# A change to a kernel

A Trainium2 kernel in raw Bass. Each change is traced through the code before it is run; then its result is given, and at the end why.

## The inputs

From the reference program:

~~~python
D_MODEL = 1024
BATCH = 1
SEQ = 1024
DEPTH = 2
GRID_W = 64
D_GROUP = 256
N_GROUPS = 4
D_MIX = N_GROUPS * D_GROUP
HEAD_DIM = 64
CONV_A_WIDTH = 31
CONV_B_WIDTH = 3
SWA_Q_HEADS = D_GROUP // HEAD_DIM
SWA_KV_HEADS = 2
SWA_WINDOW = 128
SWA_BLOCK = 128
NA_HEADS = D_GROUP // HEAD_DIM
NA_KH_MAX = 8
NA_KW = 16
ROPE_THETA = 10000.0
EPS = 1e-6
NEG_INF = -1e30
SPLIT_SIZES = (
    D_GROUP, D_GROUP, D_GROUP,
    D_GROUP, D_GROUP, D_GROUP, D_GROUP,
    SWA_Q_HEADS * HEAD_DIM, SWA_KV_HEADS * HEAD_DIM,
    SWA_KV_HEADS * HEAD_DIM, D_GROUP,
    NA_HEADS * HEAD_DIM, NA_HEADS * HEAD_DIM,
    NA_HEADS * HEAD_DIM, D_GROUP,
)
D_IN = sum(SPLIT_SIZES)
RET_HEADS = 4
RET_QK_DIM = 64
RET_V_DIM = 128
RET_CHUNK = 128
DIFF_HEADS = 4
DIFF_HEAD_DIM = 64
DIFF_V_DIM = 2 * DIFF_HEAD_DIM
Q_BLOCK = 128
FFN_HIDDEN = ((int(math.ceil(8 * D_MODEL / 3)) + 255) // 256) * 256
NORM_EPS = 1e-6
RET_Q_W = RET_HEADS * RET_QK_DIM
RET_V_W = RET_HEADS * RET_V_DIM
def setup_inputs(seed=0):
    out = dict(first_inputs(seed))
    for name, value in second_inputs(seed + 1).items():
        if name != "x":
            out[name + "_2"] = value
    return out
def setup_inputs(seed=0):
    import zlib
    import numpy as np
    out = dict(_drawn_inputs(seed))
    spreads = {}
    factors = {'conv_a_b': 2.81,
     'ln_a_b': 5.202,
     'swa_sink': 8.0,
     'na_rpb': 5.578,
     'ret_norm_2': 5.15,
     'diff_norm_2': 3.987,
     'ffn_norm_2': 2.963,
     'final_norm_2': 2.85}
    for name, (base, spread) in spreads.items():
        noise = np.random.default_rng([zlib.crc32(name.encode()), seed]).standard_normal(out[name].shape)
        drawn = base * np.exp(spread * noise) if base else spread * noise
        out[name] = __import__('jax').numpy.asarray(drawn.astype(out[name].dtype))
    for name, factor in factors.items():
        out[name] = (out[name] * factor).astype(out[name].dtype)
    return out
~~~

## The kernel

This version passes the check below. Parts that the changes do not touch are left out, as marked.

~~~python
from contextlib import ExitStack
import numpy as np
import concourse.bass as bass
from concourse import mybir
F32 = mybir.dt.float32
F32R = mybir.dt.float32r
I32 = mybir.dt.int32
ALU = mybir.AluOpType
ACT = mybir.ActivationFunctionType
P = 128
S = 1024
HALF = 512
D = 1024
KC = D // P
NB = S // P
# ... lines 16 to 18 left out
HD = 64
# ... lines 20 to 24 left out
GRID_W, KH, KW = 64, 8, 16
ROWS = S // GRID_W
ND = 2 * KH - 1
SKEW = 2 * GRID_W
BEFORE = (28, 24)
# ... lines 30 to 36 left out
C_CAW, C_CAB, C_LNG, C_LNB, C_CBW, C_SINK, C_POST = 8, 70, 72, 74, 76, 82, 86
# ... lines 38 to 47 left out
def tiles_of_round(kind, n):
    if kind == "gqa":
        return range(max(0, n - 1), min(NB, n + 2))
    if kind == "na":
        if 2 <= n <= NB - 3:
            return range(n - 2, n + 3)
        return range(0, 4) if n < 2 else range(NB - 4, NB)
    return range(0, n + 1)
def groups_of(tiles):
    tiles = list(tiles)
# ... lines 58 to 62 left out
def attention_counts(kind):
    groups = sum(4 * len(groups_of(tiles_of_round(kind, n))) for n in range(NB))
# ... lines 65 to 73 left out
def products_done(stack, i):
    first = BEFORE[stack]
# ... lines 76 to 82 left out
def heads_step(kind, n):
    return 4 * n + (9 if kind == "dif" else 7)
# ... lines 85 to 88 left out
    def __init__(self, handle, per, before=0, between=0):
        self.handle, self.per, self.before, self.between = handle, per, before, between
    def at(self, stack, l, n):
        base = self.before + (DEPTH * self.per[0] + self.between if stack else 0)
        return l * self.per[stack] + (base + n)
# ... lines 94 to 99 left out
        self.engine, self.handle, self.n = engine, handle, 0
# ... lines 101 to 114 left out
RING = ((8, 9, 10, 11, 16, 17, 18), (0, 1, 3, 5, 2, 4, 6))
W_HI = {"A22": (0, 0), "A11": (0, 1), "A12": (1, 0), "S1": (2, 0), "S3": (2, 1), "S2": (3, 0), "S4": (3, 1)}
W_LO = {"A22": (4, 0), "A11": (4, 1), "A12": (1, 1), "S1": (5, 0), "S3": (5, 1), "S2": (6, 0), "S4": (6, 1)}
G_SLOT, T_SLOT, U_SLOTS = 48, 49, (51, 52)
# ... lines 119 to 141 left out
def half_of(tile, slots, i):
    return tile[:, slots[i // 2], i % 2 * HALF:(i % 2 + 1) * HALF]
def build(nc, x_in, w_in, w_ffn, par_in, lam_in, rpb_in, c_ident, c_rope, c_gqa, c_na, c_ret, c_alibi, out):
    ctx = ExitStack()
    with ctx:
# ... lines 147 to 161 left out
        st = sb("st", [P, SLOTS, S])
        rfac = sb("rfac", [P, S])
        half = sb("half", [P, HALF])
# ... lines 165 to 182 left out
        bias_rows = nc.dram_tensor("bias_rows", (DEPTH, P, 4 * ND, GRID_W), F32, kind="Internal").ap()
# ... lines 184 to 188 left out
        esink, ssq, comb, factor = (small[:, 72 + 4 * i:76 + 4 * i] for i in range(4))
        prior = small[:, 88:96]
        token_factor = small[:, 104:112]
        ps = ctx.enter_context(nc.psum_tensor("ps", [P, 8, HALF], F32))
        sems = {}
        def signal(name, one=0, two=0, before=0, between=0):
            s = Signal(ctx.enter_context(nc.semaphore(name)), (one, two), before, between)
            sems[name] = s
            return s
# ... lines 198 to 258 left out
        ag, an, ad = (attention_counts(k) for k in ("gqa", "na", "dif"))
        both = {k: ag[k] + an[k] for k in ag}
        scored = signal("scored", both["pieces"], ad["pieces"])
        biased = signal("biased", both["pieces"], ad["pieces"])
        expd = signal("expd", both["maps"], ad["maps"])
        mixed = signal("mixed", 0, ad["units"])
        turned = signal("turned", both["groups"], ad["groups"])
        turned_out = signal("turned_out", both["groups"], ad["groups"])
        weighted = signal("weighted", both["rounds"], ad["rounds"])
        sink_ready = signal("sink_ready", ag["rounds"])
        sink_exp = signal("sink_exp", ag["rounds"])
        raw_heads = signal("raw_heads", 0, ad["rounds"])
        head_sq = signal("head_sq", 0, ad["rounds"])
# ... lines 272 to 277 stand in the diff
        r_decayed = signal("r_decayed", 0, NB)
        r_summed = signal("r_summed", 0, NB)
        r_squared = signal("r_squared", 0, NB)
        r_state = signal("r_state", 0, NB - 1)
        r_headed = signal("r_headed", 0, NB)
        r_back = signal("r_back", 0, NB)
# ... lines 284 to 303 left out
        ACC, DIAG, DIAG_LN, SQ = 22, 21, 16, (18, 19)
        ACC_X, DIAG_X, FAC_X = 11, 14, 15
        def flat(tensor, first, count):
            return tensor[:, first:first + count, :].rearrange("p a n -> p (a n)")
        def exp_buffer(kind, m):
# ... lines 309 to 311 left out
            if kind == "na":
                return space_hi[:, m % 4, :]
            return space_hi[:, m % 8, :] if m % 8 < 4 else st[:, m % 4, :]
        def exp_buffers(kind):
            return 8 if kind == "dif" else 4
        def turned_buffer(kind, g):
# ... lines 318 to 324 stand in the diff
        def head_buffer(kind, n):
            if kind == "gqa":
                return half[:, (n % 2) * 2 * P:(n % 2 + 1) * 2 * P]
            if kind == "dif":
                return rfac[:, (n % 2) * HALF:(n % 2 + 1) * HALF]
            return st[:, 10, (n % 2) * HALF:(n % 2 + 1) * HALF]
# ... lines 331 to 340 left out
        def split_index(kind, n):
            return {"gqa": 1, "na": 1 + NB + 2}[kind] + n + 1
        def rv(n, t):
            return st[:, 14 + n // 2, (n % 2) * HALF + t * P:(n % 2) * HALF + (t + 1) * P]
        def state_of(n):
            return st[:, (22, 9)[n % 2], HALF:S]
# ... lines 347 to 350 left out
        def ring(tile, p, place):
            slot, h = place
            return tile[:, RING[p % 2][slot], h * HALF:(h + 1) * HALF]
# ... lines 354 to 361 left out
        def _(sp):
            def load(pair, first):
                for j in range(2):
                    if first and j:
                        sp.wait_ge(x_in_sem[3].handle, 16)
                    if not first:
# ... lines 368 to 387 left out
            for l in range(DEPTH):
# ... lines 389 to 391 left out
                for i, c in enumerate(LAST_ORDER):
# ... lines 393 to 432 left out
        def _(pool):
            def split(stack, l, pair, free=None, heads=False):
                block0 = l * W_BLOCKS[stack] + pair * 2 + (DEPTH * W_BLOCKS[0] if stack else 0)
                for j in range(2):
                    pool.wait_ge(raw_in[j].handle, block0 * 8 + 16)
                    if free:
                        pool.wait_ge(done.handle, free[j])
                    for h in range(2):
                        if heads and j:
                            pool.wait_ge(mixed.handle, mixed.at(stack, l, LATE_SPLIT + h))
                        cols = slice(h * HALF, (h + 1) * HALF)
                        pool.tensor_tensor(w_hi[:, j, cols], w_raw[:, j, cols], ones[:, 0:1].broadcast_to([P, HALF]),
# ... lines 445 to 449 left out
            def run(stack, l, first, end, rate, skip=False, heads=False):
                if not skip:
                    split(stack, l, first, [done.at(stack, l, products_done(stack, 2 * first + j - 2)) for j in range(2)],
                          heads)
                with pool.Fori(first + 1, end) as pair:
                    at = products_done(stack, 2 * first) - 2 * first * rate
                    split(stack, l, pair, [pair * (2 * rate) + done.at(stack, l, at + (j - 2) * rate) for j in range(2)])
            def part(l, b, h, count, read=None):
                j, cols = b % 2, slice(h * HALF, (h + 1) * HALF)
# ... lines 459 to 465 left out
                pool.tensor_tensor(w_hi[:, j, cols], w_raw[:, j, cols], ones[:, 0:1].broadcast_to([P, HALF]),
# ... lines 467 to 470 left out
            def around_values(l, n, r):
# ... lines 472 to 474 left out
                pool.tensor_tensor(w_hi[:, 0, :], w_raw[:, 0, :], ones[:, 0:1].broadcast_to([P, KC * P]),
# ... lines 476 to 485 left out
            def sums(l, p):
# ... lines 487 to 499 left out
                pool.tensor_tensor(s24[:, 0:HALF], s13[:, 0:HALF], a11, ALU.add).then_inc(pair_sum.handle, 1)
                pool.wait_ge(pair_sum.handle, count(2))
                pool.tensor_tensor(s24[:, HALF:S], s24[:, 0:HALF], a12, ALU.add).then_inc(pair_sum.handle, 1)
# ... lines 503 to 529 left out
            for stack in range(2):
                first, half_end = BEFORE[stack] // 2, (BEFORE[stack] + KC) // 2
                for l in range(DEPTH):
# ... lines 533 to 538 left out
                    else:
                        run(stack, l, 0, first, 1, skip=(l == 0))
                        run(stack, l, first, half_end, 2)
# ... lines 542 to 560 left out
        def _(pe):
            def product(stack, l, n, hi, lo, chunks=KC, k0=0, before_chunk=None, between=(), after_output=False,
                        read=None, reads=(), ready=(), free=None, bank=None):
# ... lines 564 to 571 left out
                pe.wait_ge(taken.handle, taken.at(stack, l, n - 1 if free is None else free))
                i, at = 0, [(2 * b + 1) * 3 * chunks // max(1, len(between)) // 2 for b in range(len(between))]
                for k in range(chunks):
# ... lines 575 to 579 left out
                    for w, parts in ((w_hi, (hi, lo)), (w_lo, (hi,))):
                        for part in parts:
# ... lines 582 to 585 left out
                            for h in range(2):
                                last = pe.matmul(ps[:, (2 * j if bank is None else bank) + h, :], w[:, w_slot, (w_k + k) * P:(w_k + k + 1) * P],
                                                 part[:, k0 + k, h * HALF:(h + 1) * HALF],
# ... lines 589 to 598 left out
            def values(l, n, bank, ready, free, read=(), between=()):
                i, at = 0, [(2 * b + 1) * KC * NB // max(1, len(between)) // 2 for b in range(len(between))]
                for k in range(KC):
# ... lines 602 to 604 left out
                    for b in range(NB):
                        if k == 0 and b % 4 == 0:
                            free(b // 4)
# ... lines 608 to 611 left out
                        tokens = slice(b * P, (b + 1) * P)
# ... lines 613 to 632 left out
            def last_product(n, hi, lo, chunks):
# ... lines 634 to 637 left out
                for h in range(2):
                    for k in range(chunks):
                        if h and k == chunks - 2:
                            rows_of_half(0)
                        for w, part in ((w_hi, hi), (w_hi, lo), (w_lo, hi)):
                            last = pe.matmul(ps[:, 2 + h, :], w[:, w_slot, k * P:(k + 1) * P],
                                             part[:, k, h * HALF:(h + 1) * HALF],
# ... lines 645 to 647 left out
            def spread(wait, diag=DIAG, to=(5, 6), half_wait=None):
# ... lines 649 to 651 left out
                for slot in (diag, DIAG_REST[diag]):
                    for h in range(2):
                        last = pe.matmul(ps[:, to[h], :], ones_r[:, :], st_r[:, slot, h * HALF:(h + 1) * HALF],
# ... lines 655 to 664 left out
            def attention(stack, l, kind, p0, g0, r0, value, width):
                maps = 2 if kind == "dif" else 1
                units = [(n, t) for n in range(NB) for t in range(4)]
                state = {"p": 0, "g": 0, "free": None, "back": None}
                where = {}
                def scores(u, i):
                    n, t = units[u]
                    if kind == "dif":
                        for piece in pieces_of(tiles_of_round(kind, n))[i:i + 1]:
                            cols = slice(piece[0] * P, (piece[-1] + 1) * P)
                            for j in range(2):
                                p, rows = state["p"], slice(HD * j, HD * (j + 1))
                                if p == 2:
                                    pe.wait_ge(taken.handle, taken.at(stack, l, 26))
                                if p >= 4:
                                    pe.wait_ge(biased.handle, biased.at(stack, l, p0 + p - 3))
                                pe.matmul(ps[:, dif_bank(p), 0:len(piece) * P], st[rows, 4 + t, n * P:(n + 1) * P],
                                          st[rows, 18 + t, cols], start=True, stop=True).then_inc(scored.handle, 1)
                                state["p"] += 1
# ... lines 684 to 697 stand in the diff
                        for q, k in ((q_hi, k_hi), (q_lo, k_hi), (q_hi, k_lo)):
                            for j in range(2):
                                rows = slice(HD * j, HD * (j + 1))
                                last = pe.matmul(ps[:, 4 + j, 0:len(piece) * P], q[rows, c, :], k[rows, cols],
                                                 start=(q is q_hi and k is k_hi), stop=(k is k_lo))
                                if k is k_lo:
                                    last.then_inc(scored.handle, 1)
                        state["p"] += 2
                def bank_6_free():
                    if state["free"]:
                        ready, count = state["free"]
                        pe.wait_ge(ready.handle, ready.at(stack, l, count))
                def turn(u, i):
                    n, t = units[u]
                    tiles = tiles_of_round(kind, n)
                    groups = groups_of(tiles)
                    if i >= len(groups):
                        return
                    g = state["g"]
                    if i == 0:
                        if kind == "dif":
                            pe.wait_ge(mixed.handle, mixed.at(stack, l, u + 1))
                        else:
                            pe.wait_ge(expd.handle, expd.at(stack, l, (0 if kind == "gqa" else ag["maps"]) + u + 1))
                    bank_6_free()
                    e = exp_buffer(kind, maps * u)
                    for b, kt in enumerate(groups[i]):
                        c = (kt - tiles[0]) * P
                        last = pe.transpose(ps[:, 6, b * P:(b + 1) * P], e[:, c:c + P], ident)
                    last.then_inc(turned.handle, 1)
                    state["free"] = (turned_out, g0 + g + 1)
                    where.setdefault(u, []).append((g, groups[i]))
                    state["g"] += 1
                def weigh(u):
# ... lines 732 to 739 stand in the diff
                            last = pe.matmul(ps[:, 7, t * width:(t + 1) * width],
# ... lines 741 to 746 stand in the diff
                    if kind == "dif":
                        bank_6_free()
                        state["free"] = (mixed_out, r0 + n + 1)
                    else:
                        pe.wait_ge(biased.handle, biased.at(stack, l, p0 + state["p"]))
                        state["back"] = r0 + n + 1
                    for c in range(4 * width // P):
                        last = pe.transpose(ps[:, 6 if kind == "dif" else 4, c * P:(c + 1) * P],
                                            head_buffer(kind, n)[:, c * P:(c + 1) * P], ident)
                    last.then_inc(back.handle, 1)
                def step(u):
                    if 3 <= u < len(units) + 3:
                        turn(u - 3, 0)
                    if u < len(units) and kind == "dif":
                        scores(u, 0)
# ... lines 762 to 776 stand in the diff
                def evacuated(n):
                    pe.wait_ge(taken.handle, taken.at(0, l, n))
                block_of(0, before_chunk=chunk_wait(0, l, -8))
                def sums():
                    pe.wait_ge(acc_ready.handle, acc_ready.at(0, l, 0))
                    row_sums(st[:, ACC, :])
# ... lines 783 to 793 left out
                steps = attention(0, l, "gqa", 0, 0, 0,
                                  lambda t, kt: st[:, 18, kt * P + HD * (t % 2):kt * P + HD * (t % 2 + 1)], HD)
                block_of(8)
                for n in range(9, 19):
                    block_of(n, between=share("gqa", steps, n - 9))
# ... lines 799 to 801 left out
                for h in range(2):
                    for c in range(2):
                        last = pe.matmul(ps[:, 4 + h, :], ones[:, :], st[:, 12 + c, h * HALF:(h + 1) * HALF],
# ... lines 805 to 810 left out
                pe.wait_ge(mixed_out.handle, mixed_out.at(0, l, NB))
# ... lines 812 to 823 left out
                steps = attention(0, l, "na", ag["pieces"], ag["groups"], NB,
                                  lambda t, kt: st[:, 21 + kt // 4, (kt % 4) * 256 + t * HD:(kt % 4) * 256 + (t + 1) * HD],
                                  HD)
                for n in range(30, 35):
                    block_of(n, chunks=4, between=share("na", steps, n - 30))
# ... lines 829 to 832 left out
            for l in range(DEPTH):
# ... lines 834 to 839 left out
                if l == 0:
                    product(1, 0, 0, in_hi, in_lo, before_chunk=chunk_wait(1, 0, -8), between=[None, None, None, sums])
                    product(1, 0, 1, in_hi, in_lo,
                            between=[None, None, None, lambda: spread(diag_ready.mid(1), to=(4, 5))])
                    product(1, 0, 2, in_hi, in_lo,
                            between=[None, lambda: spread(diag_ready.at(1, 0, 1), DIAG_X, to=(6, 7))])
# ... lines 846 to 858 left out
                product(1, l, 12, in_hi, in_lo, ready=((0, w_part, 4), (4, w_split, 13)), free=10)
                def r_scores(n):
# ... lines 861 to 867 left out
                    for t in range(4):
                        b = HD * (t % 2)
                        last = pe.matmul(ps[:, 4 + t % 2, (t // 2) * P:(t // 2 + 1) * P], st[b:b + HD, 12 + t // 2, n * P:(n + 1) * P],
                                         st[b:b + HD, 10 + t // 2, n * P:(n + 1) * P], start=True, stop=True)
                    last.then_inc(r_scored.handle, 1)
                def r_sums(n):
# ... lines 874 to 884 left out
                    if n < NB - 1:
                        for t in range(4):
                            b = HD * (t % 2)
                            last = pe.matmul(ps[b:b + HD, 5, 256 + (t // 2) * P:256 + (t // 2 + 1) * P],
                                             st[:, 22, t * HD:(t + 1) * HD], rv(n, t), start=True, stop=True)
# ... lines 890 to 897 left out
                for n in range(NB):
                    if n >= 1:
                        product(1, l, 12 + n, in_hi, in_lo, between=[lambda: r_sums(n - 1)], free=10 if n == 1 else None,
# ... lines 901 to 911 left out
                product(1, l, 24, in_hi, in_lo, chunks=4, before_chunk=chunk_wait(1, l, 0), ready=((0, w_part, 9),), free=22, bank=2)
                product(1, l, 25, in_hi, in_lo, chunks=4, free=22, bank=0)
                pe.wait_ge(taken.handle, taken.at(1, l, 24))
                steps = attention(1, l, "dif", 0, 0, 0,
                                  lambda t, kt: st[:, 10 + kt // 2, (kt % 2) * HALF + t * P:(kt % 2) * HALF + (t + 1) * P], P)
                for n in range(26, 30):
                    first, *rest = share("dif", steps, n - 26)
                    if n > 26:
                        first()
                    product(1, l, n, in_hi, in_lo, chunks=4, between=rest if n > 26 else [first] + rest, free=25 if n == 26 else n, bank=2)
                pe.wait_ge(biased.handle, biased.at(1, l, ad["pieces"]))
                product(1, l, 30, in_hi, in_lo, chunks=4, between=share("dif", steps, 4))
# ... lines 924 to 927 left out
                def pair(p):
                    d, a = banks(p)
                    b, c = gate_banks(p)
                    to = {"P1": a, "P5": 4 if p else 7, "P6": a, "P2": b, "P7": a, "P3": c, "P4": d}
# ... lines 932 to 958 left out
                    if p == 0:
                        spread(diag_ready.at(1, l, 2), to=(4, 5), half_wait=half_diag.at(1, l, 1))
# ... lines 961 to 964 left out
                for group in FFN_GROUPS:
                    parts = (Slots(hid_hi.tile, hid_hi.slots[chunk0:]), Slots(hid_lo.tile, hid_lo.slots[chunk0:]))
                    product(1, l, n, *parts, chunks=group, before_chunk=chunk_wait(1, l, chunk0, hid_lo_ready))
# ... lines 968 to 982 left out
        def _(act):
# ... lines 984 to 988 left out
            def squares(c, scale=1.0, bank=None, turn=None):
                to = st[:, ACC, :] if c == 0 else flat(ps, bank, 2) if bank else st[:, SQ[turn % 2], :]
                act.activation(to, xt[:, c, :], ACT.Square, scale=scale).then_inc(squared.handle, 1)
# ... lines 992 to 1006 left out
            def take_factor(wait, slot=None, of=slice(5, 7)):
                act.wait_ge(spread_ready.handle, wait)
                to = rfac[:, :] if slot is None else st[:, slot, :]
                act.activation(to, ps[:, of, :], ACT.Copy).then_inc(fac_ready.handle, 1)
# ... lines 1011 to 1021 left out
            def key_hi(stack, l, kind, c):
                source, hi, _ = key_parts(kind, c)
                act.activation(hi, source, ACT.Copy).then_inc(qk_hi.handle, 1)
            def query_hi(stack, l, kind, n, p0=0):
                if n >= 2:
                    act.wait_ge(scored.handle, scored.at(stack, l, p0 + pieces_before(kind, n - 1)))
                source, hi, _ = query_parts(kind, n)
                act.activation(hi, source, ACT.Copy).then_inc(qk_hi.handle, 1)
            def attention(stack, l, kind, p0, g0, r0):
                maps = 2 if kind == "dif" else 1
                units = [(n, t) for n in range(NB) for t in range(4)]
                state = {"g": 0, "p": 0}
                def exps(u, between=None):
                    n, t = units[u]
                    tiles = tiles_of_round(kind, n)
                    if maps == 2 or t % 2 == 0:
                        state["p"] += 2 * len(pieces_of(tiles))
                    for j in range(maps):
# ... lines 1040 to 1043 left out
                        act.wait_ge(biased.handle, biased.at(stack, l, p0 + state["p"] - (1 - lane)))
# ... lines 1045 to 1051 left out
                def groups(u, i):
                    n, t = units[u]
                    for group in groups_of(tiles_of_round(kind, n))[i:i + 1]:
                        g = state["g"]
                        act.wait_ge(turned.handle, turned.at(stack, l, g0 + g + 1))
                        w = len(group) * P
                        act.activation(turned_buffer(kind, g)[:, 0:w], ps[:, 6, 0:w], ACT.Copy
                                       ).then_inc(turned_out.handle, 1)
                        state["g"] += 1
                def head_squares(n):
                    act.wait_ge(weighted.handle, weighted.at(stack, l, r0 + n + 1))
                    if n >= 2:
                        act.wait_ge(headed.handle, headed.at(stack, l, r0 + n - 1))
                    raw = raw_buffer(n)
                    act.activation(raw, ps[:, 7, :], ACT.Copy).then_inc(raw_heads.handle, 1)
                    act.wait_ge(raw_heads.handle, raw_heads.at(stack, l, n + 1))
# ... lines 1068 to 1071 left out
                def step(u):
                    if 3 <= u < len(units) + 3:
                        groups(u - 3, 0)
                    for n in range(NB):
                        if kind == "dif" and u == heads_step(kind, n) + 2:
                            act.wait_ge(back.handle, back.at(stack, l, n + 1))
                            act.activation(st[:, 4:8, n * P:(n + 1) * P], ps[:, 6, :].rearrange("p (c q) -> p c q", c=4),
                                           ACT.Identity, scale=cur[:, C_DN:C_DN + 1]).then_inc(mixed_out.handle, 1)
# ... lines 1080 to 1109 left out
            act.dma_start(st[:, 6, 0:DEPTH * 4 * HD], lam_in).then_inc(lam_sem.handle, 16)
            for l in range(DEPTH):
# ... lines 1112 to 1115 left out
                for i, slot in enumerate((19, 20, 17)):
                    act.wait_ge(taken.handle, taken.at(0, l, i + 1))
                    for a in range(4):
                        to = 32 * (a ^ 1)
                        act.dma_start(st[to:to + 32, i, :], st[32 * a:32 * a + 32, slot, :]).then_inc(swapped[i].handle, 16)
# ... lines 1121 to 1136 left out
                steps = attention(0, l, "gqa", 0, 0, 0)
# ... lines 1138 to 1145 left out
                act.wait_ge(scored.handle, scored.at(0, l, ag["pieces"]))
# ... lines 1147 to 1149 left out
                rows = bias_rows[l]
                for to, of in ((rows[0:64], raw), (rows[64:128, 1:4 * ND], raw[:, 0:4 * ND - 1]),
                               (rows[64:128, 0:1], raw[:, 0:1])):
                    act.dma_start(to, of[:, :, 0:GRID_W]).then_inc(rows_in.handle, 16)
# ... lines 1154 to 1184 left out
                act.wait_ge(mixed_out.handle, mixed_out.at(0, l, 2 * NB))
# ... lines 1186 to 1188 left out
            for l in range(DEPTH):
# ... lines 1190 to 1214 left out
                act.wait_ge(mixed_out.handle, mixed_out.at(1, l, NB))
# ... lines 1216 to 1235 left out
                def pair_rounded(p, i):
# ... lines 1237 to 1254 left out
                    to = sl_r[:, RING[p % 2][slot], 0:S if i < 3 else HALF]
                    act.activation(to, source, ACT.Copy).then_inc(pair_hi.handle, 1)
                def carry(p, i):
# ... lines 1258 to 1268 left out
                    to, of = ((ps[:, b, :], a), (half[:, :], 4 if p else 7), (ps[:, c, :], a), (ps[:, d, :], a))[i]
                    act.activation(to, ps[:, of, :], ACT.Copy).then_inc(carried.handle, 1)
# ... lines 1271 to 1354 left out
        def _(dve):
# ... lines 1356 to 1362 left out
            def evacuate_values(l, n, bank, slot, q):
                dve.wait_ge(done.handle, done.at(1, l, n + 2))
                for h in range(2):
                    to = st[:, slot + 2 * h:slot + 2 * h + 2, :].rearrange("p a (b x) -> p (a b) x", b=2)
# ... lines 1367 to 1415 left out
            def rsqrt(x, y, t, steps=(0, 1, 2, 3)):
                if 0 in steps:
                    link(dve.tensor_scalar(t.bitcast(I32), x.bitcast(I32), 1, None, ALU.logical_shift_right))
                    link(dve.tensor_scalar(y.bitcast(I32), t.bitcast(I32), -1.0, float(0x5F3759DF), ALU.mult, ALU.add))
                for _ in range(len(steps) - (0 in steps)):
# ... lines 1421 to 1423 left out
            def row_root(wait, count, after=None, bank=4, turn=None):
# ... lines 1425 to 1434 left out
                for _ in range(3):
# ... lines 1436 to 1444 left out
            def diagonals(diag, bank, first=0):
                rounded, work = ps[:, bank, 8:16], ps[:, bank, 16:24]
                for slot, part, b in ((diag, rounded, first), (DIAG_REST[diag], work, 0)):
                    last = dve.tensor_tensor(st_r[:, slot, b * P:NB * P].rearrange("p (b c) -> p b c", b=NB - b),
                                             ident.unsqueeze(1).broadcast_to([P, NB - b, P]),
                                             part[:, b:NB].unsqueeze(2).broadcast_to([P, NB - b, P]), ALU.mult)
# ... lines 1451 to 1462 left out
            def attention(stack, l, kind, p0, g0, r0, bias, finish):
                maps = 2 if kind == "dif" else 1
                m0 = ag["maps"] if kind == "na" else 0
                width = P if kind == "dif" else HD
                units = [(n, t) for n in range(NB) for t in range(4)]
                state = {"p": 0}
                def scores(u, i):
                    n, t = units[u]
                    tiles = tiles_of_round(kind, n)
                    for piece in pieces_of(tiles)[i:i + 1]:
                        for j in range(2):
                            m = 2 * u + j if kind == "dif" else u + j
                            i = 2 * t + j if kind == "dif" else t + j
                            first = cur[:, C_SINK + i:C_SINK + i + 1] if kind == "gqa" else 3.0e38
                            dve.wait_ge(scored.handle, scored.at(stack, l, p0 + state["p"] + 1))
                            if piece[0] > tiles[0]:
                                first = negm[:, n % 2, i:i + 1]
                                dve.wait_ge(biased.handle, biased.at(stack, l, p0 + state["p"] + 1 - 2))
                            elif m >= exp_buffers(kind):
                                turned_units = (m - exp_buffers(kind)) // maps + 1
                                gi = sum(len(groups_of(tiles_of_round(kind, units[v][0]))) for v in range(turned_units))
                                dve.wait_ge(turned.handle, turned.at(stack, l, g0 + gi))
                            dve.sem_inc(dve_step)
                            a, w = (piece[0] - tiles[0]) * P, len(piece) * P
                            dve.tensor_tensor_reduce(exp_buffer(kind, m)[:, a:a + w], ps[:, dif_bank(state["p"]) if kind == "dif" else 4 + j, 0:w],
                                                     bias(n, t if kind == "dif" else t + j)[:, a:a + w], -SCALE, first,
                                                     ALU.add, ALU.min, negm[:, n % 2, i:i + 1]).then_inc(biased.handle, 1)
                            state["p"] += 1
                def sink(n):
                    dve.wait_ge(biased.handle, biased.at(stack, l, p0 + state["p"]))
                    dve.tensor_tensor(comb, negm[:, n % 2, 0:4], cur[:, C_SINK:C_SINK + 4], ALU.subtract
                                      ).then_inc(sink_ready.handle, 1)
                def mix(u):
                    n, t = units[u]
# ... lines 1497 to 1510 left out
                def heads(n):
                    if kind == "dif":
                        rsqrt(stat[:, 0:4], root[:, 0:4], tmp[:, 0:4], (3,))
                        link(dve.tensor_tensor(factor, root[:, 0:4],
                                               rinv[:, n % 2, :].rearrange("p (a b) -> p a b", b=2)[:, :, 0], ALU.mult))
                    else:
                        dve.wait_ge(expd.handle, expd.at(stack, l, m0 + 4 * n + 4))
                        total = lsum[:, n % 2, 0:4]
                        if kind == "gqa":
# ... lines 1520 to 1533 stand in the diff
                    if u < len(units) and kind == "dif":
                        scores(u, 0)
# ... lines 1536 to 1542 stand in the diff
                        scores(u - u % 2, u % 2)
                    if kind == "dif" and u % 4 == 1 and u >= 9:
                        rsqrt(stat[:, 0:4], root[:, 0:4], tmp[:, 0:4], (2,))
                    if u < len(units) and kind == "dif":
                        scores(u, 1)
                    if kind != "dif" and u % 4 == 2 and 2 <= u // 4 + 1 < NB:
                        query_lo(stack, l, kind, u // 4 + 1)
                    for n in range(NB):
                        if kind == "dif" and u == heads_step(kind, n) - 1:
                            head_root(n)
                        if kind != "na" and u == heads_step(kind, n):
                            heads(n)
                    if kind == "gqa" and u % 4 == 3 and u < len(units):
# ... lines 1556 to 1572 left out
            def lambdas():
                dve.wait_ge(lam_sem.handle, 16)
                dve.wait_ge(mask_in.handle, 16)
                lam = st[:, 6, 0:DEPTH * 4 * HD].rearrange("p (l v d) -> p l v d", l=DEPTH, v=4)
                for l in range(DEPTH):
                    for i in range(2):
                        k = 2 * l + i
                        link(dve.tensor_tensor_reduce(st[:, 7, k * HD:(k + 1) * HD], lam[:, l, 2 * i, :], lam[:, l, 2 * i + 1, :],
# ... lines 1581 to 1592 left out
            for l in range(DEPTH):
# ... lines 1594 to 1611 left out
                def tap(acc, source, weight, d, first):
                    a, b = max(0, -d), S - max(0, d)
                    if first:
# ... lines 1615 to 1620 left out
                def conv_taps(count):
                    for _ in range(min(count, len(taps))):
                        k, c = taps.pop(0)
                        w = cur[:, C_CAW + TAPS_A * c + k:C_CAW + TAPS_A * c + k + 1]
                        link(tap(st[:, 12 + c, :], st[:, 14 + c, :], w, k - mid, k == mid))
                def gate(k):
                    dve.wait_ge(tanh_ready.handle, tanh_ready.at(0, l, 2 + k + 1))
# ... lines 1628 to 1639 stand in the diff
                    if stage == 0:
                        dve.wait_ge(taken.handle, taken.at(0, l, 18 + 3 * i))
                        link(dve.tensor_tensor(cx, st[:, 8, :], st[:, 9, :], ALU.mult))
                        link(tap(y, cx, w(1), 0, True))
                        link(tap(y, cx, w(0), -1, False))
                        link(tap(y, cx, w(2), 1, False))
# ... lines 1646 to 1663 left out
                dve.wait_ge(vt_ready.handle, vt_ready.at(0, l, 2))
                evacuate(0, l, 7, st[:, 8, :])
                gate_input(1)
                key_lo(0, l, "gqa", 0, 1)
                query_lo(0, l, "gqa", 0)
                query_lo(0, l, "gqa", 1)
# ... lines 1670 to 1676 stand in the diff
                    for i, work in enumerate(share("gqa", steps, n - 9)):
                        work()
                        conv_taps(2 if i == 2 else 1)
                        if i == 1 and n <= 16:
                            gate(n - 9)
# ... lines 1682 to 1719 left out
                for c in range(2):
                    key_lo(0, l, "na", c, 1 + NB + c + 1)
# ... lines 1722 to 1724 left out
                query_lo(0, l, "na", 0)
                query_lo(0, l, "na", 1)
# ... lines 1727 to 1731 left out
                def bias_of_heads(first):
                    rows = by_row[:, first * ND:(first + 2) * ND]
                    link(dve.scalar_tensor_tensor(rows, rows, 1.0 / SCALE,
                                                  mask[:, 0:GRID_W].unsqueeze(1).broadcast_to([P, 2 * ND, GRID_W]),
# ... lines 1736 to 1741 left out
                def na_bias(n, t):
                    if 2 <= n <= NB - 3:
                        return inner_h[:, t, :]
                    r = 2 * tiles_of_round("na", n)[0] - 2 * n + KH - 1
                    return table_h[:, t, r * GRID_W:(r + 8) * GRID_W]
                dve.tensor_tensor(inner_h, table_h[:, :, 3 * GRID_W:13 * GRID_W],
                                  mask[:, GRID_W:11 * GRID_W].unsqueeze(1).broadcast_to([P, 4, 10 * GRID_W]),
# ... lines 1749 to 1755 stand in the diff
                    if c == KC - KEPT:
                        dve.wait_ge(x_back.handle, x_back.at(0, l, 16))
                    add_to_x(0, l, 28 + c, c)
                dve.wait_ge(mixed_out.handle, mixed_out.at(0, l, 2 * NB))
                split_lo(0, l, 0, lambda c: st[:, c, :], chunks=range(4, 8))
# ... lines 1761 to 1763 left out
            for l in range(DEPTH):
# ... lines 1765 to 1809 left out
                def r_next(n):
                    dve.wait_ge(r_summed.handle, r_summed.at(1, l, n + 1))
                    if n < NB - 1:
                        for t in range(4):
                            b = HD * (t % 2)
                            a = slice(t * P, (t + 1) * P)
                            i = dve.scalar_tensor_tensor(state_of(n + 1)[b:b + HD, a], state_of(n)[b:b + HD, a],
                                                         chunk_decay(t), ps[b:b + HD, 5, 256 + (t // 2) * P:256 + (t // 2 + 1) * P],
# ... lines 1818 to 1825 left out
                    dve.tensor_tensor(half[:, :].rearrange("p (t e) -> p t e", t=4),
                                      ps[:, 6, :].rearrange("p (t e) -> p t e", t=4),
                                      root[:, 0:4].unsqueeze(2).broadcast_to([P, 4, P]), ALU.mult
# ... lines 1829 to 1853 left out
                steps = attention(1, l, "dif", 0, 0, 0, lambda n, t: space_lo[:, t, S - (n + 1) * P:S], None)
                for c in range(2, KC - 1):
                    for work in share("dif", steps, c - 2):
                        work()
                    add_to_x(1, l, 24 + c, c, bank=2 if c < 6 else None)
                dve.wait_ge(mixed_out.handle, mixed_out.at(1, l, NB))
# ... lines 1860 to 1864 left out
                def halves(c):
                    return xt[:, c, 0:HALF], xt[:, c, HALF:S]
                def op_sums(i):
                    t4 = half_of(sl, X_LO["T4"], i)
                    (x0, _), (y0, y1), g = halves(i), halves(4 + i), 4 + i
# ... lines 1870 to 1889 left out
                def pair_rest(p):
# ... lines 1891 to 1893 left out
                    for i, (hi, lo, source) in enumerate((
                            (sl_r[:, RING[p % 2][0], :], sl_r[:, RING[p % 2][4], :], raw[:, HALF:3 * HALF]),
                            (ring(sl_r, p, (1, 0)), ring(sl_r, p, (1, 1)), raw[:, 3 * HALF:4 * HALF]))):
# ... lines 1897 to 1909 left out
                def hidden(p):
                    d, a = banks(p)
                    g, t, to = sl[:, G_SLOT, :], sl[:, T_SLOT, :], sl[:, U_SLOTS[p % 2], :]
# ... lines 1913 to 2011 left out
def constants():
# ... lines 2013 to 2025 left out
    na = np.concatenate([col, np.repeat(row, GRID_W, axis=1)], axis=1)
# ... lines 2027 to 2051 left out
def weight_stream(i):
# ... lines 2053 to 2057 left out
    for l in range(DEPTH):
# ... lines 2059 to 2061 left out
        rows = np.concatenate([np.arange(512)] + head_columns(512) + [np.arange(768, 1024)])
        blocks += half_blocks(i["w_out"][l], (rows[:512], rows[512:]))
    for l in range(DEPTH):
# ... lines 2065 to 2068 left out
        for group in FFN_GROUPS:
            rows = np.arange(P * chunk, P * (chunk + group))
# ... lines 2071 to 2075 left out
    return np.stack([np.concatenate([weight_block(i[name][l], every, c) for name in ("w_up_2", "w_gate_2")], axis=1)
                     for l in range(DEPTH) for c in columns(0, HC)])
# ... lines 2078 to 2117 left out
~~~

## The check

Each version is built for the chip and then run in the instruction-level simulator with its race detector on. The run must end, and the outputs must be finite and agree with the reference within bounds. A version can fail by a data race, a semaphore race, a deadlock, NaN or inf, wrong values, a read of memory that it has not written, or a refusal by the build. The simulator fills memory that was never written with NaN and refuses most reads of bytes that still belong to an earlier tile.

## Change 1, to the kernel above

~~~diff
--- before.py
+++ after.py
@@ -272,6 +272,7 @@
         headed = signal("headed", both["rounds"], ad["rounds"])
         back = signal("back", both["rounds"], ad["rounds"])
         mixed_out = signal("mixed_out", both["rounds"], ad["rounds"])
+        rated = signal("rated", both["rounds"])
         alibi_in = signal("alibi_in", 0, 16)
         retc_in = signal("retc_in", 0, 16)
         r_scored = signal("r_scored", 0, NB)
@@ -318,7 +319,11 @@
             if kind == "gqa":
                 g %= 3
                 return flat(st, 21, 2)[:, 3 * P * (g + 2):3 * P * (g + 3)]
+            if kind == "na":
+                return st[:, (8, 9, 1, 2)[g % 8 // 2], (g % 2) * HALF:(g % 2 + 1) * HALF]
             return st[:, 8 + (g % 4) // 2, (g % 2) * HALF:(g % 2 + 1) * HALF]
+        def weighted_pair(n):
+            return ps[:, 7, (n % 2) * 2 * P:(n % 2 + 1) * 2 * P]
         def raw_buffer(n):
             return st[:, 15, (n % 2) * HALF:(n % 2 + 1) * HALF]
         unread = mask_gqa[:, :].bitcast(mybir.dt.bfloat16)
@@ -684,14 +689,14 @@
                         return
                     if t == 0 and i == 0:
                         pe.wait_ge(qk_lo.handle, qk_lo.at(stack, l, split_index(kind, n)))
-                    if state["back"]:
-                        pe.wait_ge(mixed_out.handle, mixed_out.at(stack, l, state["back"]))
-                        state["back"] = None
                     _, q_hi, q_lo = query_parts(kind, n)
                     c = t // 2
                     _, k_hi, k_lo = key_parts(kind, c)
                     for piece in pieces_of(tiles_of_round(kind, n))[i:i + 1]:
                         p = state["p"]
+                        if state["back"]:
+                            pe.wait_ge(rated.handle, rated.at(stack, l, state["back"]))
+                            state["back"] = None
                         if p >= 2:
                             pe.wait_ge(biased.handle, biased.at(stack, l, p0 + p))
                         cols = slice(piece[0] * P, (piece[-1] + 1) * P)
@@ -732,8 +737,7 @@
                     n, t = units[u]
                     tiles = tiles_of_round(kind, n)
                     if t == 0 and n >= 1:
-                        free = raw_heads if kind == "dif" else headed
-                        pe.wait_ge(free.handle, free.at(stack, l, r0 + n))
+                        pe.wait_ge(raw_heads.handle, raw_heads.at(stack, l, n))
                     for g, group in where[u]:
                         pe.wait_ge(turned_out.handle, turned_out.at(stack, l, g0 + g + 1))
                         for b, kt in enumerate(group):
@@ -741,6 +745,26 @@
                                              turned_buffer(kind, g)[:, b * P:(b + 1) * P],
                                              value(t, kt), start=(kt == tiles[0]), stop=(kt == tiles[-1]))
                     if t == 3:
+                        last.then_inc(weighted.handle, 1)
+                def weigh_pair(u):
+                    n, t = units[u]
+                    tiles = tiles_of_round(kind, n)
+                    if t == 0 and n >= 2:
+                        pe.wait_ge(mixed_out.handle, mixed_out.at(stack, l, r0 + n - 1))
+                    place = {}
+                    for v in (u, u + 1):
+                        for g, group in where[v]:
+                            place.update({(v, kt): (g, b) for b, kt in enumerate(group)})
+                    g, _ = where[u + 1][-1]
+                    pe.wait_ge(turned_out.handle, turned_out.at(stack, l, g0 + g + 1))
+                    for kt in tiles:
+                        for v in (u, u + 1):
+                            g, b = place[v, kt]
+                            rows = slice(HD * (v - u), HD * (v - u + 1))
+                            last = pe.matmul(weighted_pair(n)[rows, t // 2 * P:(t // 2 + 1) * P], value(t + v - u, kt),
+                                             turned_buffer(kind, g)[:, b * P:(b + 1) * P],
+                                             start=(kt == tiles[0]), stop=(kt == tiles[-1]))
+                    if t == 2:
                         last.then_inc(weighted.handle, 1)
                 def turn_back(n):
                     pe.wait_ge(headed.handle, headed.at(stack, l, r0 + n + 1))
@@ -762,15 +786,17 @@
                     for n in range(NB):
                         if u == heads_step(kind, n) + 2:
                             turn_back(n)
-                    if 4 <= u < len(units) + 4:
+                    if kind != "dif":
+                        if u % 2 and 5 <= u < len(units) + 5:
+                            weigh_pair(u - 5)
+                        if u < len(units):
+                            scores(u - u % 2, u % 2)
+                    elif 4 <= u < len(units) + 4:
                         weigh(u - 4)
                     if 3 <= u < len(units) + 3:
                         turn(u - 3, 1)
-                    if u < len(units):
-                        if kind == "dif":
-                            scores(u, 1)
-                        else:
-                            scores(u - u % 2, u % 2)
+                    if u < len(units) and kind == "dif":
+                        scores(u, 1)
                 return [lambda u=u: step(u) for u in range(STEPS)]
             for l in range(DEPTH):
                 block_of = lambda n, **k: product(0, l, n, in_hi, in_lo, **k)
@@ -1520,14 +1546,15 @@
                             dve.wait_ge(sink_exp.handle, sink_exp.at(stack, l, n + 1))
                             link(dve.tensor_tensor(total, total, esink, ALU.add))
                         link(dve.reciprocal(factor, total))
-                        dve.wait_ge(weighted.handle, weighted.at(stack, l, r0 + n + 1))
-                    outputs = raw_buffer(n) if kind == "dif" else ps[:, 7, 0:4 * width]
                     if n >= 2:
                         dve.wait_ge(back.handle, back.at(stack, l, r0 + n - 1))
-                    dve.tensor_tensor(head_buffer(kind, n)[:, 0:4 * width].rearrange("p (t e) -> p t e", t=4),
-                                      outputs.rearrange("p (t e) -> p t e", t=4),
-                                      factor.unsqueeze(2).broadcast_to([P, 4, width]), ALU.mult
-                                      ).then_inc(headed.handle, 1)
+                    to = head_buffer(kind, n)[:, 0:4 * width].rearrange("p (t e) -> p t e", t=4)
+                    factors = factor.unsqueeze(2).broadcast_to([P, 4, width])
+                    if kind == "dif":
+                        dve.tensor_tensor(to, raw_buffer(n).rearrange("p (t e) -> p t e", t=4), factors, ALU.mult
+                                          ).then_inc(headed.handle, 1)
+                    else:
+                        dve.tensor_copy(to, factors).then_inc(headed.handle, 1)
                 def step(u):
                     if kind == "dif" and 2 <= u < len(units) + 2:
                         mix(u - 2)
@@ -1536,7 +1563,13 @@
                     for n in range(NB):
                         if finish and u == heads_step(kind, n) + 2:
                             dve.wait_ge(back.handle, back.at(stack, l, r0 + n + 1))
-                            finish(n).then_inc(mixed_out.handle, 1)
+                            y = st[:, finish:finish + 2, n * P:(n + 1) * P]
+                            dve.scalar_tensor_tensor(y, ps[:, 4, 0:2 * P].rearrange("p (c q) -> p c q", c=2), 0.5, y,
+                                                     ALU.mult, ALU.mult).then_inc(rated.handle, 1)
+                            dve.wait_ge(rated.handle, rated.at(stack, l, r0 + n + 1))
+                            dve.wait_ge(weighted.handle, weighted.at(stack, l, r0 + n + 1))
+                            dve.tensor_tensor(y, weighted_pair(n).rearrange("p (c q) -> p c q", c=2), y, ALU.mult
+                                              ).then_inc(mixed_out.handle, 1)
                     if kind == "na" and heads_step(kind, 0) <= u <= heads_step(kind, NB - 1) and u % 4 == 3:
                         heads(u // 4 - 1)
                     if u < len(units) and kind != "dif":
@@ -1628,12 +1661,6 @@
                     link(dve.scalar_tensor_tensor(st[:, (4, 5, 0, 1, 2, 3, 6, 7)[k], :], st[:, 10 + k % 2, :], 1.0,
                                                   st[:, 8 + k % 2, :],
                                                   ALU.add, ALU.mult))
-                def back_to_chunks(first):
-                    def finish(n):
-                        y = st[:, first:first + 2, n * P:(n + 1) * P]
-                        return dve.scalar_tensor_tensor(y, ps[:, 4, 0:2 * P].rearrange("p (c q) -> p c q", c=2), 0.5, y,
-                                                        ALU.mult, ALU.mult)
-                    return finish
                 def gated_conv(i, stage):
                     cx, y = st[:, 10, :], st[:, 11, :]
                     w = lambda k: cur[:, C_CBW + TAPS_B * i + k:C_CBW + TAPS_B * i + k + 1]
@@ -1670,7 +1697,7 @@
                 steps = attention(0, l, "gqa", 0, 0, 0,
                                   lambda n, t: mask_gqa[:, (tiles_of_round("gqa", n)[0] - n + 1) * P:
                                                         (tiles_of_round("gqa", n)[-1] - n + 2) * P],
-                                  back_to_chunks(4))
+                                  4)
                 conv_taps(4)
                 evacuate(0, l, 8, st[:, 8, :])
                 for n in range(9, 19):
@@ -1749,7 +1776,7 @@
                                   ALU.add).then_inc(bias_ready.handle, 1)
                 add_to_x(0, l, 29, 1)
                 dve.wait_ge(bias_ready.handle, bias_ready.at(0, l, 1))
-                steps = attention(0, l, "na", ag["pieces"], ag["groups"], NB, na_bias, back_to_chunks(6))
+                steps = attention(0, l, "na", ag["pieces"], ag["groups"], NB, na_bias, 6)
                 for c in range(2, KC - 1):
                     for work in share("na", steps, c - 2):
                         work()
~~~

### Trace

1. The hunks in order.
- New semaphore `rated`, `both["rounds"]` = 16 per layer, stack 0 only.
- `turned_buffer` for "na": eight half-slots in `st` slots 8, 9, 1, 2. New `weighted_pair(n)`: bank 7, columns (n%2)*256 to +256.
- PE `scores`: the `state["back"]` wait moves inside the piece loop and goes from `mixed_out` to `rated`; it guards bank 4.
- PE `weigh`: now "dif" only, waits `raw_heads` n.
- PE `weigh_pair`: matmuls into bank 7, partitions 0-63 and 64-127, waits `mixed_out`, `turned_out`, increments `weighted`.
- PE `step`: `weigh_pair(u - 5)` at odd u, `scores` moved ahead of `turn(u - 3, 1)`.
- DVE `heads`: the `weighted` wait is removed; `head_buffer` receives broadcast factors by `tensor_copy`.
- DVE `step`: y scaled from bank 4 (`rated`), then multiplied from bank 7 (`mixed_out`).
- `back_to_chunks` removed; `finish` becomes 4 or 6.

2. Counts. DVE increments `rated` once per round, 8 for "gqa" and 8 for "na", which gives 16 and matches `both["rounds"]`. DVE waits `r0 + n + 1`; PE waits `state["back"] = r0 + n + 1`. `weighted` is incremented at `t == 2`, once per round. `weigh_pair` runs at u = 5, 7, ..., 35 for units 0, 2, ..., 30; the old code already needed step 35 and `turn_back(7)` at 28 + 9 = 37, so `STEPS` suffices. In `weigh`, r0 is 0 for "dif", so `n` equals `r0 + n`.

3. Are the turns issued before `weigh_pair` needs them? At step u it takes units u-5 and u-4, whose `turn(·, 0)` and `turn(·, 1)` ran at steps u-2 and u-1. `where` is filled. The wait `turned_out` at `g0 + g + 1` for the last group of unit u+1 counts all earlier copies of ACT's `groups`.

4. Reuse of turned buffers. The printed `groups` writes `turned_buffer(kind, g)` after waiting only `turned` g+1. For "gqa", three buffers of 384 columns, one group per unit: group g overwrites g-3. Turn g is issued at step g+3. Even unit v is weighed at step v+5 and overwritten after the turn at step v+6; odd unit v is weighed at v+4. The turn's increment follows the matmuls on PE, and the Trainium skill, "TensorE: Matmul & The Clock Gate", states that matmuls start and end in program order. Closed. For "na", five tiles in a 512-column bank need two groups per unit (the body of `groups_of` is left out). Units v, v+1, v+2 and the first group of v+3 are turned by step v+6; at step v+5, `turn(v+2, 0)` precedes `weigh_pair(v)`, so five groups are live, within eight. Group g+8 is turned at step v+7 or later. Closed by `g % 8`.

5. Are slots 1 and 2 free during "na"? `gate` writes slots 4, 5, 0, 1, 2, 3, 6, 7; slots 0-3 are the first half of the mix, consumed by the `chunks=4` products before block 30. `split_lo(..., chunks=range(4, 8))` comes afterwards for the second half only. Products read hi and lo parts, whose slots are left out; the printed lines show no reader of slots 1 and 2 in steps of "na".

6. Values. `weighted_pair(n)[rows, c*P...]` = value(t+j)ᵀ · turned, shape [64, 128], for head 2c+j on rows 64j. `head_buffer` holds factor t in columns t*64 to t*64+63; the transpose of columns c*128 onward puts head 2c on rows 0-63 and head 2c+1 on rows 64-127. The layouts match the old transposed output, and y becomes 0.5·factor·gate·output, the same product. Each DVE instruction has one PSUM input. Output start partition 64 already appears in `r_sums` as `ps[b:b + HD, 5, ...]` and is a legal column tile.

7. Accumulation. The two interleaved groups lie in quadrants 0-1 and 2-3, and a `start` clears bits only in the quadrants it writes. The c=0 groups finish before the c=1 groups start; clearing bits leaves data intact. Sound.

8. Bank 4. `turn_back(n)` at step 4n+9 writes bank 4 and sets `state["back"]`. In that step `scores(u-1, 1)` has a piece only for five-tile "na" rounds; otherwise the flag carries to `scores` at step 4n+10. Either way the first score matmul waits `rated` n+1, which the DVE read of bank 4 increments. The next `turn_back` waits `biased` for scores issued after that wait. No cycle: DVE's `rated` instruction needs only `back`.

9. Bank 7, write after read of the same bytes. `weigh_pair` for round n, t=0, waits `mixed_out` at `r0 + n - 1`, the DVE read of round n-2, same half. For "na" rounds 0 and 1, `pe.wait_ge(mixed_out.handle, mixed_out.at(0, l, NB))` covers the "gqa" reads. By address this is closed.

10. Bank 7, by bank. Round 0: pairs at steps 5 and 7, `weighted` 1. At step 9, PE issues `turn(6, 0)`, `turn_back(0)` with `back` 1, then `weigh_pair(4)`: round 1, t=0, n < 2, so its only wait is `turned_out`. It writes `ps[:, 7, 256:384]` on all four quadrants. At DVE step 9: wait `back` 1, the `rated` instruction, waits `rated` 1 and `weighted` 1, then the read of `ps[:, 7, 0:256]` on 128 partitions. What orders the DVE read against the round 1 matmuls? `weighted` 1 was raised at step 7, before them; `back` 1 precedes them; PE waits `rated` only after them, in `scores`, and `rated` fires before the bank 7 read anyway. Neither side waits on the other.

11. Middle round n=3: at step 21, `weigh_pair(16)` waits `mixed_out` 3, the read of round 2, while DVE reads round 3 in columns 256-511 and PE writes columns 0-127. Also `weigh_pair(18)` at step 23 has no `mixed_out` wait: in "gqa" `turn(19,0)` and `turn(20,0)` wait `expd` of units whose scores DVE biased earlier or later, so it may or may not be covered, which changes nothing. Round 7's read at step 37 has no following pair. The old code held bank 7 with `headed` at `r0 + n` before any new write; that wait is gone.

12. Is disjoint-column access allowed? The Trainium skill, "PSUM — Partial Sum Buffer", states that two engines on one bank and quadrant collide even at different addresses, and that PSUM is to be guarded by bank and quadrant. Both accesses follow `back` 1 and neither side waits on the other, so they are unordered on every schedule and can be close in time.

13. Remaining places. `heads` without the `weighted` wait reads only `factor`, linked after `reciprocal`, and waits `back` n-1 for `head_buffer`. The "dif" order of `weigh`, `turn`, `scores(u, 1)` is unchanged.

14. Weighing. Counts, layouts and buffer rotations close. The first fault is the bank 7 conflict of step 10: PE's round 1 matmuls against DVE's read of round 0, in "gqa" of layer 0, repeated each round. It passes only if the detector judges by bytes alone; the unseen use of slots 1 and 2 ranks lower. The forecast is a data race.

Verdict before the run: it fails with a data race (chance of passing: 33 in 100).

### Result

The version failed with a data race.

~~~text
PsumBankConflict: PSUM bank conflict (core 0): DVE READ(ps) and the earlier PE WRITE(ps) both use PSUM bank 7, partitions 0-31, and nothing orders them: the earlier instruction is PE instruction #628 and engine DVE is only synchronized with PE instructions through #623.
Prior Instruction I-2931 :  PE Matmult out=[dt.float32@ps_set+3840:[[4096, 64], [1, 128]]] in=[dt.float32@st_55_set+22912:[[23552, 128], [1, 128]], dt.float32@st_55_set+18688:[[23552, 128], [1, 64]]] start_tensor_calc=False stop_tensor_calc=True tile_size=(128, 64) tile_position=(0, 0) 
Current Instruction I-22742 : DVE TensorTensor wait:S[weighted]>=1 out=[dt.float32@st_55_set+4096:[[23552, 128], [1024, 2], [1, 128]]] in=[dt.float32@ps_set+3584:[[4096, 128], [1, 256]], dt.float32@st_55_set+4096:[[23552, 128], [1024, 2], [1, 128]]] op=AluOpType.mult  update:S[mixed_out]++1
~~~

## Trying a fix

Step 10 found it: the message's DVE read, behind `weighted` 1, meets PE instruction #628 in bank 7, DVE being synchronized only through #623. Round n must wait for round n-1's read, so `weigh_pair` needs `mixed_out` at `r0 + n` from n = 1; alternate halves share the bank.

~~~diff
--- before.py
+++ after.py
@@ -750,6 +750,6 @@
                     n, t = units[u]
                     tiles = tiles_of_round(kind, n)
-                    if t == 0 and n >= 2:
-                        pe.wait_ge(mixed_out.handle, mixed_out.at(stack, l, r0 + n - 1))
+                    if t == 0 and n >= 1:
+                        pe.wait_ge(mixed_out.handle, mixed_out.at(stack, l, r0 + n))
                     place = {}
                     for v in (u, u + 1):
~~~

Round n's first pair comes at PE step 4n+5, after `turn_back(n - 1)`. DVE needs only that `back` and the `weighted` raised at step 4n+3 to reach `mixed_out` at `r0 + n`, so the wait closes no cycle, and no count changes. Every later bank 7 write follows the previous round's read. The remaining risk is a fault hidden behind this one, chiefly the use of `st` slots 1 and 2 in "na", whose other readers are partly left out. Chance of passing: 80 in 100.

The patched version passed the check.

The run bears out the bank 7 cause and the absence of a cycle; the patched version was not run on a chip. The patch cures the fault: the wait names DVE's bank 7 read. It gives up the overlap of that read with the next round's first pair, and the later `rated` wait in `scores` now orders nothing more. The forecast's "DVE needs only that `back` and the `weighted`" leaves out DVE's wait on its own `rated`, which needs nothing more from PE. If DVE read bank 7 earlier, PE would still have to wait for that read.

## Why change 1 failed

The rule is in the message and in the Trainium skill, "PSUM — Partial Sum Buffer": two engines on one bank and quadrant collide even at disjoint columns. Before the change, PE's wait on `headed` at `r0 + n` protected these lines.

By that page a chip is harmed whenever the accesses overlap: `PSUM_COLLISION` and mostly wrong reads (not run).

The trace in hindsight. The forecast was right. Step 10 decided it, naming the pair the message reports; step 12 supplied the rule.

Step 8 is false for the last rounds: "The next `turn_back` waits `biased` for scores issued after that wait". Scores end at step 31, so none lie between `turn_back(6)` at 33 and `turn_back(7)` at 37. In "gqa", `headed` 8 closes that case, raised after DVE's own wait on `rated` 7.

Step 5 is false where it places the `chunks=4` products "before block 30": the printed loop runs blocks 30 to 34, also `chunks=4`, between the steps of "na".

Steps 2 (`STEPS`), 4 (`groups_of`), 5 (hi and lo slots) and 8 (`pieces_of`) rested on left-out lines. Step 11 left `weigh_pair(18)` open; in the patched version the wait in `weigh_pair(16)`, now on `mixed_out` 4, covers it. The message settles that the detector judges by bank. The patched version keeps slots `(8, 9, 1, 2)`, so the simulator finds no fault there.

To carry over. When a change double-buffers by splitting one PSUM bank into column halves, check that accesses by any two of TensorE, VectorE and ScalarE to the same quadrants of that bank are ordered, including accesses to different halves.
